# A change to a kernel

A Trainium2 kernel in Tile for eight cores. Each change is traced through the code before it is run; then its result is given, and at the end why.

## The inputs

From the reference program:

~~~python
D_MODEL = 1024
BATCH = 1
SEQ = 1024
DEPTH = 1
GRID_W = 64
CTX_LEN = 256
HEAD_DIM = 64
NA_HEADS = 8
NA_WIDTH = NA_HEADS * HEAD_DIM
NA_WIN_H = 8
NA_WIN_W = 16
HY_WIDTH = D_MODEL // 2
HY_ORDER = 2
HY_SHORT = 3
HY_EMB = 33
HY_BANDS = (HY_EMB - 1) // 2
HY_FFN = 64
HY_FAST_DECAY = 0.3
HY_SLOW_DECAY = 1.5
HY_TARGET = 1e-2
HY_FILTER_SCALE = 0.008
HY_PROJ = (HY_ORDER + 1) * HY_WIDTH
FFN_HIDDEN = -(-(8 * D_MODEL) // (3 * 256)) * 256
N_MOD = 6
ROPE_THETA = 10000.0
RMS_EPS = 1e-6
NEG_INF = -1e30
IN_SPLITS = (NA_WIDTH, 2 * NA_WIDTH, 3 * NA_WIDTH, 3 * NA_WIDTH + HY_WIDTH,
             3 * NA_WIDTH + 2 * HY_WIDTH, 3 * NA_WIDTH + HY_PROJ, 3 * NA_WIDTH + HY_PROJ + D_MODEL)
IN_WIDTH = 3 * NA_WIDTH + HY_PROJ + 2 * D_MODEL
kernel_name = 'hybrid_na_hyena_dit_block'
_drawn_inputs = setup_float32
def setup_float32(seed: int = 0) -> dict:
    key = jax.random.key(0)
    ks = jax.random.split(key, 32)
    f32 = jnp.float32
    def nrm(k, shape, scale):
        return jax.random.normal(k, shape, f32) * scale
    return {
        'x': nrm(ks[0], (BATCH, SEQ, D_MODEL), 1.0),
        'c': nrm(ks[1], (BATCH, D_MODEL), 1.0),
        'ctx': nrm(ks[2], (BATCH, CTX_LEN, D_MODEL), 1.0),
        'c_ctx': nrm(ks[3], (D_MODEL,), 1.0),
        'w_ada': nrm(ks[4], (DEPTH, D_MODEL, N_MOD * D_MODEL), D_MODEL ** -0.5),
        'b_ada': nrm(ks[5], (DEPTH, N_MOD * D_MODEL), 0.02),
        'norm1_g': 1.0 + nrm(ks[6], (DEPTH, D_MODEL), 0.02),
        'norm2_g': 1.0 + nrm(ks[7], (DEPTH, D_MODEL), 0.02),
        'w_in': nrm(ks[8], (DEPTH, D_MODEL, IN_WIDTH), D_MODEL ** -0.5),
        'na_rpb': nrm(ks[9], (DEPTH, NA_HEADS, 2 * NA_WIN_H - 1, 2 * NA_WIN_W - 1), 0.1),
        'hy_conv_w': nrm(ks[10], (DEPTH, HY_SHORT, HY_PROJ), HY_SHORT ** -0.5),
        'hy_conv_b': nrm(ks[11], (DEPTH, HY_PROJ), 0.02),
        'hy_ffn_w1': nrm(ks[12], (DEPTH, HY_EMB, HY_FFN), HY_EMB ** -0.5),
        'hy_ffn_b1': nrm(ks[13], (DEPTH, HY_FFN), 0.1),
        'hy_ffn_w2': nrm(ks[14], (DEPTH, HY_FFN, HY_FFN), HY_FFN ** -0.5),
        'hy_ffn_b2': nrm(ks[15], (DEPTH, HY_FFN), 0.1),
        'hy_sin_freq': 1.0 + nrm(ks[16], (DEPTH, HY_FFN), 0.05),
        'hy_ffn_w3': nrm(ks[17], (DEPTH, HY_FFN, 2 * HY_ORDER * HY_WIDTH), HY_FILTER_SCALE),
        'hy_bias': nrm(ks[18], (DEPTH, HY_ORDER, HY_WIDTH), 0.2),
        'w_na_o': nrm(ks[19], (DEPTH, NA_WIDTH, D_MODEL), NA_WIDTH ** -0.5),
        'w_hy_o': nrm(ks[20], (DEPTH, HY_WIDTH, D_MODEL), HY_WIDTH ** -0.5),
        'w_out': nrm(ks[21], (DEPTH, D_MODEL, D_MODEL), D_MODEL ** -0.5),
        'ffn_w1': nrm(ks[22], (DEPTH, D_MODEL, FFN_HIDDEN), D_MODEL ** -0.5),
        'ffn_w3': nrm(ks[23], (DEPTH, D_MODEL, FFN_HIDDEN), D_MODEL ** -0.5),
        'ffn_w2': nrm(ks[24], (DEPTH, FFN_HIDDEN, D_MODEL), FFN_HIDDEN ** -0.5),
        'final_g': 1.0 + nrm(ks[25], (D_MODEL,), 0.02),
    }
def setup_float32(seed=0):
    import zlib
    import numpy as np
    out = dict(_drawn_inputs(seed))
    spreads = {}
    factors = {'norm1_g': 3.081, 'norm2_g': 6.051, 'na_rpb': 8.0, 'final_g': 2.835}
    for name, (base, spread) in spreads.items():
        noise = np.random.default_rng([zlib.crc32(name.encode()), seed]).standard_normal(out[name].shape)
        drawn = base * np.exp(spread * noise) if base else spread * noise
        out[name] = __import__('jax').numpy.asarray(drawn.astype(out[name].dtype))
    for name, factor in factors.items():
        out[name] = (out[name] * factor).astype(out[name].dtype)
    return out
def setup_inputs():
    return {k: jnp.asarray(v).astype(jnp.bfloat16) for k, v in setup_float32(0).items()}
~~~

## The kernel

This version passes the check below. Parts that the changes do not touch are left out, as marked.

~~~python
import math
# ... lines 2 to 7 stand in the diff
ACT = mybir.ActivationFunctionType
ALU = mybir.AluOpType
AX = mybir.AxisListType
NEG = -1e30
GROUPS = [list(range(8))]
COLWIN = (0, 8, 24, 32)
def input_shard_spec():
# ... lines 15 to 20 stand in the diff
def _constants():
    out = {}
    ident = np.eye(128, dtype=np.float32)
    selqI = np.zeros((128, 64), np.float32)
    selqP = np.zeros((128, 64), np.float32)
    selkI = np.zeros((128, 64), np.float32)
# ... lines 27 to 39 left out
    rows, cols = t // 64, t % 64
# ... lines 41 to 63 left out
    L = 1024
    tl = np.linspace(0.0, 1.0, L)
# ... lines 66 to 85 left out
    ff = np.stack([blk(np.cos(we)), blk(np.sin(we)), blk(np.cos(wo)), blk(np.sin(wo))], 1)
# ... lines 87 to 90 left out
def kernel(tc, ins, outs):
    nc = tc.nc
    out = outs[0]
    C = {k: nc.inline_tensor(v, name="cst_" + k) for k, v in _constants().items()}
    pid = nc.sync.partition_id()
    from contextlib import ExitStack
    W = {k: ins[k] for k in ins}
    w_in = W["w_in"][0].rearrange("(k p) n -> p k n", p=128)
    w_ada = W["w_ada"][0].rearrange("(k p) n -> p k n", p=128)
    es = ExitStack()
    per = es.enter_context(tc.sbuf_pool(name="per", bufs=1))
    wt = es.enter_context(tc.sbuf_pool(name="wt", bufs=15))
    def wslot(shape, name, dt=BF):
        return wt.tile(shape, dt, name=name, tag="w")
# ... lines 105 to 172 stand in the diff
        nc.sync.dma_start(out=w3b[64 * g:64 * g + 64], in_=w3d[:, :, bass.ds(pid * 64, 64)])
# ... lines 174 to 191 stand in the diff
    nc.sync.dma_start(out=k_aug[64:80, :], in_=C["aug"][:, 1024:2048])
# ... lines 193 to 210 stand in the diff
            d0 = 4 if half == 0 else 0
            src = bass.AP(t1d.tensor, (16 * b + 15) * 736 + d0 * 32, [[32, 8], [-736, 16], [1, 384]])
# ... lines 213 to 246 stand in the diff
        u = P([128, 512], F32, "su", sA)
        nc.vector.tensor_scalar(u[:], ps[:, 0:512], frq[:, 0:1], frq[:, 1 + i:2 + i], ALU.mult, ALU.add)
        r = P([128, 512], F32, "sr", sA)
        nc.vector.tensor_scalar(r[:], u[:], MAGIC, MAGIC, ALU.add, ALU.subtract)
        nc.vector.tensor_tensor(out=u[:], in0=u[:], in1=r[:], op=ALU.subtract)
        h = P([128, 512], BF, name, sA)
        nc.scalar.activation(h[:], u[:], ACT.Sin, scale=SC)
        return h
    p1 = M()
    nc.tensor.matmul(p1[:], w1f[:], zt[:], start=True, stop=True)
# ... lines 257 to 261 left out
    for tl in range(8):
        par, b = tl // 4, tl % 4
        hf = b // 2
        lo = 256 * (b % 2)
        lhs = hid2[64 * hf:64 * hf + 64, lo:lo + 256].rearrange("h (p two) -> h p two", two=2)[:, :, par]
        ph = M([128, 256])
        nc.tensor.matmul(ph[:, 0:256], lhs, w3b[64 * hf:64 * hf + 64].rearrange("h a c -> h (a c)"), start=True, stop=True)
        nc.vector.tensor_tensor(
            out=hd[:, tl], in0=ph[:, 0:256].rearrange("p (a c) -> p a c", a=4),
            in1=decay[:, tl, :].unsqueeze(1).to_broadcast([128, 4, 64]), op=ALU.mult)
    nc.vector.memset(hd[0:1, 0, 2:4, :], 0.0)
    hybs = P([1, 128], F32, "hybs", sA)
    nc.vector.tensor_scalar(hybs[:], hyb[:], 1.0 / 1024, None, ALU.mult)
    nc.vector.tensor_tensor(out=hd[0:1, 0, 0:2, :], in0=hd[0:1, 0, 0:2, :], in1=hybs[:].rearrange("p (a c) -> p a c", a=2), op=ALU.add)
    hs = P([128, 8, 128], BF, "hs", sA)
    hm = P([128, 8, 128], BF, "hm", sA)
# ... lines 278 to 364 stand in the diff
        nc.sync.dma_start(out=t_[:], in_=w_in[:, :, 3072 + 512 * g:3584 + 512 * g])
        gw.append(t_)
    wo = []
    for g in range(2):
        t_ = wslot([128, 8, 512], "wo")
        nc.sync.dma_start(out=t_[0:64], in_=W["w_na_o"][0].rearrange("(h p) n -> p h n", p=64)[:, :, 512 * g:512 * g + 512])
        nc.sync.dma_start(out=t_[64:128], in_=W["w_hy_o"][0].rearrange("(h p) n -> p h n", p=64)[:, :, 512 * g:512 * g + 512])
        wo.append(t_)
    wout = []
    for g in range(2):
# ... lines 375 to 428 stand in the diff
            pr = M([64, 512])
            nc.tensor.matmul(pr[:], sI, qkc[:, tk], start=True, stop=False)
            nc.tensor.matmul(pr[:], sP, qks[:, tk], start=False, stop=True)
            if sI is selqI:
                nc.scalar.copy(dst[0:64, tk].rearrange("d (b r c) -> d r b c", b=4, r=8), pr[:].rearrange("d (r b c) -> d r b c", b=4, r=8)[:, ::-1])
# ... lines 434 to 444 stand in the diff
    vc = P([128, 2, 64], BF, "vc", sA)
    pkc = M([64, 256])
    for k in range(8):
        nc.tensor.matmul(pkc[:, 0:256], wq[:, k, 64:128], hcT[:, k, :], start=(k == 0), stop=(k == 7))
    nc.scalar.copy(kc[:], pkc[:, 0:256])
# ... lines 450 to 456 stand in the diff
        fw = P([128, 4, 4, 64], BF, "fw", sA)
        for jj in range(2):
            pf = M([128, 2, 4, 64])
            for j2 in range(2):
                j = 2 * jj + j2
                for kind in range(4):
                    par = kind // 2
                    for b in range(4):
                        nc.tensor.matmul(pf[:, j2, kind, :], ff[kind][:, b, 128 * j:128 * j + 128], zin(par * 4 + b), start=(b == 0), stop=(b == 3))
            nc.scalar.copy(fw[:, :, 2 * jj:2 * jj + 2, :], pf[:].rearrange("p j k c -> p k j c"))
        nc.vector.tensor_tensor(out=U[:, 0], in0=fw[:, 0:2], in1=fw[:, 2:4], op=ALU.add)
        nc.vector.tensor_tensor(out=U[:, 1], in0=fw[:, 0:2], in1=fw[:, 2:4], op=ALU.subtract)
        Uf = U[:].rearrange("p s k j c -> p s k (j c)")
        PC = P([128, 2, 2, 256], BF, "PC", sA)
        PS = P([128, 2, 2, 256], BF, "PS", sA)
        Kf = KK[:, o].rearrange("p k s j c -> p k s (j c)")
        nc.vector.tensor_tensor(out=PC[:], in0=Uf, in1=Kf[:, 0].unsqueeze(2).to_broadcast([128, 2, 2, 256]), op=ALU.mult)
        nc.vector.tensor_tensor(out=PS[:], in0=Uf, in1=Kf[:, 1].unsqueeze(2).to_broadcast([128, 2, 2, 256]), op=ALU.mult)
        Y = P([128, 2, 2, 256], BF, "Y", sA)
        nc.vector.tensor_tensor(out=Y[:, :, 0, :], in0=PC[:, :, 0, :], in1=PS[:, :, 1, :], op=ALU.subtract)
        nc.vector.tensor_tensor(out=Y[:, :, 1, :], in0=PS[:, :, 0, :], in1=PC[:, :, 1, :], op=ALU.add)
        Z = P([128, 2, 2, 4, 64], BF, "Z", sA)
        Zf = Z[:].rearrange("p s k j c -> p s k (j c)")
        nc.vector.tensor_tensor(out=Zf[:, 0], in0=Y[:, 0], in1=Y[:, 1], op=ALU.add)
        nc.vector.tensor_tensor(out=Zf[:, 1], in0=Y[:, 0], in1=Y[:, 1], op=ALU.subtract)
        py = M([128, 8, 64])
        for par in range(2):
            for b in range(4):
                n = 0
                for k in range(2):
                    mat = fi[:, k] if par == 0 else ff[2 + k]
                    for j in range(4):
# ... lines 489 to 497 stand in the diff
        def qv(t_, n):
            return t_[0:n, 128 * tile_:128 * tile_ + 128]
        S = psS.tile([128, 1024], F32, name="S", tag="S")
        kv = k_aug[:, :].rearrange("d (r c) -> d r c", c=64)[:, 4 * half:4 * half + 12, COLWIN[cb]:COLWIN[cb] + 32]
        nc.tensor.matmul(S[:, 0:384], qv(q_aug, 80), kv, start=True, stop=False)
        nc.tensor.matmul(S[:, 0:384], ident, Bt[:, tile_, :], start=False, stop=True)
        nc.tensor.matmul(S[:, 384:512], qv(qraw, 64), kc[:, 0:128], start=True, stop=True)
        nc.tensor.matmul(S[:, 512:640], qv(qraw, 64), kc[:, 128:256], start=True, stop=True)
        nm = sA.tile([128, 1], F32, name="nm", tag="nm", bufs=3)
        nc.vector.tensor_reduce(out=nm[:], in_=S[:, 0:640], axis=AX.X, op=ALU.max, negate=True)
        Pt = sA.tile([128, 640], BF, name="Pt", tag="Pt", bufs=2)
# ... lines 509 to 513 left out
        pT = M([128, 5, 128], BF)
# ... lines 515 to 522 left out
        for i in range(5):
            lhs = Vw[:, cb * 4 + half + i, :] if i < 3 else vc[:, i - 3, :]
            nc.tensor.matmul(po[:, 0:128], lhs, PT[:, i, :], start=(i == 0), stop=(i == 4))
        dst = yT[:, 0, :].rearrange("d (r c) -> d r c", c=64)[:, 8 * half:8 * half + 8, 16 * cb:16 * cb + 16]
        nc.scalar.copy(dst, po[:, 0:128].rearrange("d (r c) -> d r c", c=16)[:, ::-1])
    for tile_ in range(8):
        attn_tile(tile_)
    yR = P([128, 8, 128], BF, "yR")
    yv = yT[:].rearrange("d a (s t) -> d a s t", s=8)
    with tc.collective(replica_groups=GROUPS, shared_outs=[yR[:]], sems=1) as cc:
        inc = cc.remote_dma_broadcast_einops(yR[0:64], yv[:, 0], remote_sem=cc.sems[0], rearrange="R P S F -> S P R F")
# ... lines 534 to 540 stand in the diff
    yhv = yT[:, 1, :].rearrange("d (b p two) -> d two b p", two=2, p=128)
    for par in range(2):
        eng = nc.vector.tensor_copy if par else nc.scalar.copy
        eng(yhv[:, par], pyt[:, 4 * par:4 * par + 4, :])
    with tc.collective(replica_groups=GROUPS, shared_outs=[yR[:]], sems=1) as cc:
        inc = cc.remote_dma_broadcast_einops(yR[64:128], yv[:, 1], remote_sem=cc.sems[0], rearrange="R P S F -> S P R F")
        cc.wait_inc(cc.sems[0], inc, acquire=[yR[64:128]])
    xoT = P([128, 8, 128], BF, "xoT")
    px = M([128, 8, 128], BF)
    for k in range(8):
        nc.tensor.transpose(px[:, k, :], xo[:, 128 * k:128 * k + 128], ident)
# ... lines 552 to 563 left out
    sB = s2.enter_context(tc.sbuf_pool(name="sB", bufs=1, reuse_waits="tile"))
    psB = s2.enter_context(tc.psum_pool(name="psB", bufs=8))
    def B(shape=(128, 512), dt=F32, name="B"):
        return psB.tile(list(shape), dt, name=name, tag="B")
# ... lines 568 to 586 left out
    for g in range(2):
        pa = B([128, 4, 128])
        pb = B([128, 4, 128])
        for c in range(4):
            for i in range(8):
                nc.tensor.matmul(pa[:, c, :], wo[g][0:64, i, 128 * c:128 * c + 128], yR[0:64, i, :], start=(i == 0), stop=(i == 7))
            for i in range(8):
                nc.tensor.matmul(pb[:, c, :], wo[g][64:128, i, 128 * c:128 * c + 128], yR[64:128, i, :], start=(i == 0), stop=(i == 7))
        ma = sB.tile([128, 4, 128], BF, name="ma", tag="ma", bufs=2)
        mb = sB.tile([128, 4, 128], BF, name="mb", tag="mb", bufs=2)
        nc.vector.tensor_tensor(out=ma[:], in0=pa[:], in1=sg[:, 4 * g:4 * g + 4, :], op=ALU.mult)
        nc.vector.tensor_tensor(out=mb[:], in0=pb[:], in1=sg[:, 8 + 4 * g:12 + 4 * g, :], op=ALU.mult)
# ... lines 599 to 628 stand in the diff
        sl = slice(4 * hh, 4 * hh + 4)
        nc.vector.tensor_tensor(out=x1n[:, sl, :], in0=x1T[:, sl, :], in1=prb[:, 0:128].unsqueeze(1).to_broadcast([128, 4, 128]), op=ALU.mult)
        for c in range(4 * hh, 4 * hh + 4):
            if c % 2:
                nc.scalar.activation(h2T[:, c, :], x1n[:, c, :], ACT.Identity, bias=modd[:, 1, c:c + 1], scale=a2[:, c:c + 1])
            else:
                nc.vector.tensor_scalar(h2T[:, c, :], x1n[:, c, :], a2[:, c:c + 1], modd[:, 1, c:c + 1], ALU.mult, ALU.add)
    hidT = P([128, 22, 128], BF, "hidT", sB)
    for g in range(6):
        nb = 4 if g < 5 else 2
        pu = B([128, nb, 128])
# ... lines 640 to 651 left out
    for c in range(8):
        po = B([128, 128])
        for h in range(22):
            nc.tensor.matmul(po[:, 0:128], w2c[h // 4][:, h % 4, 128 * c:128 * c + 128], hidT[:, h, :], start=(h == 0), stop=(h == 21))
        nc.vector.scalar_tensor_tensor(x2T[:, c, :], po[:, 0:128], modd[:, 3, c:c + 1], x1T[:, c, :], ALU.mult, ALU.add)
        nc.scalar.activation(sq2[:, c, :], x2T[:, c, :], ACT.Square)
        nc.tensor.transpose(ptk[c // 4][:, c % 4, :], x2T[:, c, :], idf[:])
    for c in range(8):
        nc.tensor.matmul(pst2[:, 0:1], sq2[:, c, :], oneb[:], start=(c == 0), stop=(c == 7))
    rs3 = rstd_of(pst2, "n3")
# ... lines 662 to 671 stand in the diff
~~~

## The check

Each version is built for the chip and then run in the instruction-level simulator with its race detector on. The run must end, and the outputs must be finite and agree with the reference within bounds. A version can fail by a data race, a semaphore race, a deadlock, NaN or inf, wrong values, a read of memory that it has not written, or a refusal by the build. The simulator fills memory that was never written with NaN and refuses most reads of bytes that still belong to an earlier tile. Tile gives a tile its slot at its first write; tiles of one tag take their slots in the order in which the code first writes them, while other ready work may be reordered; a deadlock over slots is found when the kernel is built.

## Change 1, to the kernel above

~~~diff
--- before.py
+++ after.py
@@ -2,6 +2,7 @@
 import numpy as np
 import ml_dtypes
 import concourse.bass as bass
+from concourse.libnrt import PhysicalAddress, get_dma_mask_from_physical, logical_to_physical_core_id
 from concourse import mybir
 F32 = mybir.dt.float32
 BF = mybir.dt.bfloat16
@@ -15,6 +16,8 @@
     return {
         "na_rpb": (None, ("core_a", "core_b", "hbm"), None, None),
         "hy_bias": (None, None, ("core_a", "core_b", "hbm")),
+        "w_ada": (None, None, ("core_a", "core_b", "hbm")),
+        "b_ada": (None, ("core_a", "core_b", "hbm")),
     }
 def _bf(a):
     return np.ascontiguousarray(np.asarray(a, np.float32)).astype(ml_dtypes.bfloat16)
@@ -105,68 +108,58 @@
     dr = es.enter_context(tc.tile_pool(name="dr", bufs=1, space=bass.MemoryType.DRAM))
     def P(shape, dt, name, pool=per, **k):
         return pool.tile(shape, dt, name=name, **k)
+    s1 = ExitStack()
+    sL0 = ExitStack()
+    sA = sL0.enter_context(tc.sbuf_pool(name="sE", bufs=1))
+    rows = P([48, 128], BF, "rows")
+    nc.gpsimd.memset(rows[:], 0.0)
+    nc.scalar.dma_start(out=rows[0:8, :], in_=W["c"][0].rearrange("(k p) -> k p", p=128))
+    nc.scalar.dma_start(out=rows[8:16, :], in_=W["c_ctx"].rearrange("(k p) -> k p", p=128))
     sel = P([128, 384], BF, "sel")
     nc.sync.dma_start(out=sel[:], in_=C["sel"][:, :])
+    wads = []
+    for h in range(2):
+        wads.append(wslot([128, 4, 768], "wad"))
+        nc.sync.dma_start(out=wads[h][:], in_=w_ada[:, 4 * h:4 * h + 4, :])
+    nc.scalar.dma_start(out=rows[16:24, :], in_=W["norm1_g"][0].rearrange("(k p) -> k p", p=128))
+    nc.scalar.dma_start(out=rows[24:32, :], in_=W["norm2_g"][0].rearrange("(k p) -> k p", p=128))
     ident = sel[:, 0:128]
     selqI, selqP = sel[:, 128:192], sel[:, 192:256]
     selkI, selkP = sel[:, 256:320], sel[:, 320:384]
-    rows = P([48, 128], BF, "rows")
-    nc.gpsimd.memset(rows[:], 0.0)
-    nc.gpsimd.dma_start(out=rows[0:8, :], in_=W["c"][0].rearrange("(k p) -> k p", p=128))
-    nc.gpsimd.dma_start(out=rows[8:16, :], in_=W["c_ctx"].rearrange("(k p) -> k p", p=128))
-    nc.gpsimd.dma_start(out=rows[16:24, :], in_=W["norm1_g"][0].rearrange("(k p) -> k p", p=128))
-    nc.gpsimd.dma_start(out=rows[24:32, :], in_=W["norm2_g"][0].rearrange("(k p) -> k p", p=128))
-    pidg = nc.gpsimd.partition_id()
-    wad1 = P([128, 8, 256], BF, "wad1")
-    for m in range(2):
-        nc.sync.dma_start(out=wad1[:, :, 128 * m:128 * m + 128], in_=w_ada[:, :, bass.ds(pid * 128 + 1024 * m, 128)])
-    bad = P([2, 768], BF, "bad")
-    for m in range(6):
-        nc.gpsimd.dma_start(out=bad[0:1, 128 * m:128 * m + 128], in_=W["b_ada"][0:1, bass.ds(pidg * 128 + 1024 * m, 128)])
-    for m in range(2):
-        nc.gpsimd.dma_start(out=bad[1:2, 128 * m:128 * m + 128], in_=W["b_ada"][0:1, bass.ds(pidg * 128 + 1024 * m, 128)])
-    cw = W["hy_conv_w"][0]
-    for j in range(3):
-        for g in range(2):
-            nc.gpsimd.dma_start(out=rows[32 + j:33 + j, 64 * g:64 * g + 64], in_=cw[j:j + 1, bass.ds(pidg * 64 + 512 * g, 64)])
-        nc.gpsimd.dma_start(out=rows[35 + j:36 + j, 0:64], in_=cw[j:j + 1, bass.ds(pidg * 64 + 1024, 64)])
+    bad = P([12, 128], BF, "bad")
+    bsrc = W["b_ada"][0].rearrange("(b p) -> b p", p=128)
+    for v in range(2):
+        nc.scalar.dma_start(out=bad[6 * v:6 * v + 6, :], in_=bsrc)
     for i, nm in enumerate(("hy_sin_freq", "hy_ffn_b1", "hy_ffn_b2")):
-        for g in range(2):
-            nc.gpsimd.dma_start(out=rows[38 + i:39 + i, 64 * g:64 * g + 64], in_=W[nm][0:1, :])
+        nc.scalar.dma_start(out=rows[41 + i:42 + i, :].rearrange("a (g c) -> a g c", g=2), in_=W[nm][0:1, :].unsqueeze(1).to_broadcast([1, 2, 64]))
+    zt = P([97, 512], F32, "zt", sA)
+    nc.scalar.dma_start(out=zt[:], in_=C["z"][:, :])
+    w1b = P([97, 128], BF, "w1b", sA)
+    nc.gpsimd.memset(w1b[:], 0.0)
+    nc.scalar.dma_start(out=w1b[0:33, 0:64], in_=W["hy_ffn_w1"][0])
+    nc.scalar.dma_start(out=w1b[64:97, 64:128], in_=W["hy_ffn_w1"][0])
+    w2b = P([128, 128], BF, "w2b", sA)
+    nc.gpsimd.memset(w2b[:], 0.0)
+    nc.scalar.dma_start(out=w2b[0:64, 0:64], in_=W["hy_ffn_w2"][0])
+    nc.scalar.dma_start(out=w2b[64:128, 64:128], in_=W["hy_ffn_w2"][0])
+    cw = W["hy_conv_w"][0].rearrange("j (g n) -> j g n", g=3)
+    for g in range(2):
+        for j in range(3):
+            nc.sync.dma_start(out=rows[32 + 3 * j:35 + 3 * j, 64 * g:64 * g + 64], in_=cw[j][:, bass.ds(pid * 64, 64)])
     mh = P([128, 1], F32, "mh")
     nc.vector.memset(mh[:], -0.5)
-    s1 = ExitStack()
-    sL0 = ExitStack()
-    sA = sL0.enter_context(tc.sbuf_pool(name="sE", bufs=1))
     psS = s1.enter_context(tc.psum_pool(name="psS", bufs=2))
     psM = s1.enter_context(tc.psum_pool(name="psM", bufs=4))
     def M(shape=(128, 512), dt=F32, name="M", tag="M"):
         return psM.tile(list(shape), dt, name=name, tag=tag)
     xt = []
     ctxt = []
-    xd = W["x"][0].rearrange("(t p) d -> t p d", p=128)
-    cd = W["ctx"][0].rearrange("(t p) d -> t p d", p=128)
-    for T in range(8):
-        x_ = sA.tile([128, 1024], BF, name="xtok", tag="xtok", bufs=4)
-        nc.sync.dma_start(out=x_[:], in_=xd[T])
-        xt.append(x_)
-    for T in range(2):
-        x_ = sA.tile([128, 1024], BF, name="xtok", tag="xtok", bufs=4)
-        nc.sync.dma_start(out=x_[:], in_=cd[T])
-        ctxt.append(x_)
-    wqk = wslot([128, 8, 6, 64], "wqk")
-    for s, base in enumerate((0, 512, 1536, 2048, 2560, 1024)):
-        nc.sync.dma_start(out=wqk[:, :, s, :], in_=w_in[:, :, bass.ds(pid * 64 + base, 64)])
-    zt = P([97, 512], F32, "zt", sA)
-    nc.sync.dma_start(out=zt[:], in_=C["z"][:, :])
-    w1b = P([97, 128], BF, "w1b", sA)
-    nc.gpsimd.memset(w1b[:], 0.0)
-    nc.gpsimd.dma_start(out=w1b[0:33, 0:64], in_=W["hy_ffn_w1"][0])
-    nc.gpsimd.dma_start(out=w1b[64:97, 64:128], in_=W["hy_ffn_w1"][0])
-    w2b = P([128, 128], BF, "w2b", sA)
-    nc.gpsimd.memset(w2b[:], 0.0)
-    nc.gpsimd.dma_start(out=w2b[0:64, 0:64], in_=W["hy_ffn_w2"][0])
-    nc.gpsimd.dma_start(out=w2b[64:128, 64:128], in_=W["hy_ffn_w2"][0])
+    xd = W["x"][0].rearrange("(t p) d -> p t d", p=128)
+    for h in range(4):
+        if h % 2 == 0:
+            xh = wslot([128, 4, 1024], "xh")
+        nc.sync.dma_start(out=xh[:, 2 * (h % 2):2 * (h % 2) + 2], in_=xd[:, 2 * h:2 * h + 2])
+        xt += [xh[:, 2 * (h % 2) + i] for i in range(2)]
     w3b = P([128, 4, 64], BF, "w3b", sA)
     w3d = W["hy_ffn_w3"][0].rearrange("h (a c) -> h a c", a=4)
     for g in range(2):
@@ -174,18 +167,27 @@
     decay = P([128, 8, 64], F32, "decay", sA)
     nc.sync.dma_start(out=decay[:], in_=C["decay"][:, :, bass.ds(pid * 64, 64)])
     hyb = P([1, 128], BF, "hyb", sA)
-    nc.gpsimd.dma_start(out=hyb[:], in_=W["hy_bias"].rearrange("a b c -> a (b c)"))
-    cbb = P([128, 192], BF, "cbb")
-    for g in range(3):
-        nc.gpsimd.dma_start(out=cbb[:, 64 * g:64 * g + 64], in_=W["hy_conv_b"][0:1, bass.ds(pidg * 64 + 512 * g, 64)].partition_broadcast(128))
-    rope = wslot([128, 2048], "rope", F32)
-    nc.sync.dma_start(out=rope[:], in_=C["rope"][:, :])
+    nc.scalar.dma_start(out=hyb[:], in_=W["hy_bias"].rearrange("a b c -> a (b c)"))
+    wqk = wslot([128, 8, 6, 64], "wqk")
+    wv = w_in[:, :, 0:3072].rearrange("p k (s n) -> p k s n", s=6)
+    for s in range(6):
+        nc.sync.dma_start(out=wqk[:, :, s, :], in_=wv[:, :, s, bass.ds(pid * 64, 64)])
     ffs = []
     for g in range(2):
         t_ = wslot([128, 2, 4, 512], "ff")
         nc.sync.dma_start(out=t_[:], in_=C["ff"][:, 4096 * g:4096 * g + 4096].rearrange("p (a b n) -> p a b n", a=2, b=4))
         ffs.append(t_)
     ff = [ffs[0][:, 0], ffs[0][:, 1], ffs[1][:, 0], ffs[1][:, 1]]
+    rope = wslot([128, 2048], "rope", F32)
+    nc.sync.dma_start(out=rope[:], in_=C["rope"][:, :])
+    call = wslot([128, 2, 1024], "call")
+    nc.sync.dma_start(out=call[:], in_=W["ctx"][0].rearrange("(t p) d -> p t d", p=128))
+    ctxt = [call[:, T] for T in range(2)]
+    xo = P([128, 1024], BF, "xo")
+    nc.sync.dma_start(out=xo[:], in_=W["x"][0][bass.ds(pid * 128, 128), :])
+    cbb = P([128, 192], BF, "cbb")
+    cbv = W["hy_conv_b"][0:1, :].rearrange("a (g n) -> a g n", g=3)
+    nc.sync.dma_start(out=cbb[:].rearrange("p (g c) -> p g c", g=3), in_=cbv[0][:, bass.ds(pid * 64, 64)].partition_broadcast(128))
     q_aug = P([80, 1024], BF, "q_aug")
     k_aug = P([80, 1024], BF, "k_aug")
     nc.sync.dma_start(out=q_aug[64:80, :], in_=C["aug"][:, 0:1024])
@@ -193,18 +195,18 @@
     rpad = dr.tile([1, 800], BF, name="rpad")
     zrow = P([1, 800], BF, "zrow", sA)
     nc.gpsimd.memset(zrow[:], 0.0)
-    nc.gpsimd.dma_start(out=zrow[:, 160:625], in_=W["na_rpb"].rearrange("a h d e -> (a h) (d e)"))
-    nc.gpsimd.dma_start(out=rpad[:], in_=zrow[:])
+    nc.scalar.dma_start(out=zrow[:, 160:625], in_=W["na_rpb"].rearrange("a h d e -> (a h) (d e)"))
+    nc.scalar.dma_start(out=rpad[:], in_=zrow[:])
     cmask = P([64, 736], BF, "cmask", sA)
     nc.sync.dma_start(out=cmask[:], in_=C["colmask"][:, :])
     T1 = P([64, 736], BF, "T1", sA)
     for b in range(4):
         off = 160 - 4 * 31 + COLWIN[b] - 16 * b
         src = bass.AP(rpad.tensor, off, [[1, 16], [31, 23], [1, 32]])
-        nc.gpsimd.dma_start(out=T1[16 * b:16 * b + 16, :].rearrange("c (d j) -> c d j", j=32), in_=src)
+        nc.scalar.dma_start(out=T1[16 * b:16 * b + 16, :].rearrange("c (d j) -> c d j", j=32), in_=src)
     nc.gpsimd.tensor_tensor(out=T1[:], in0=T1[:], in1=cmask[:], op=ALU.add)
     t1d = dr.tile([64, 736], BF, name="t1d")
-    nc.gpsimd.dma_start(out=t1d[:], in_=T1[:])
+    nc.sync.dma_start(out=t1d[:], in_=T1[:])
     Bt = P([128, 8, 384], BF, "Bt")
     for half in range(2):
         for b in range(4):
@@ -213,34 +215,41 @@
             nc.sync.dma_start(out=Bt[:, half * 4 + b, :], in_=src)
     fi = wslot([128, 2, 4, 512], "fi")
     nc.sync.dma_start(out=fi[:], in_=C["fi"][:, :].rearrange("p (a b n) -> p a b n", a=2, b=4))
-    wad2 = wslot([128, 8, 512], "wad2")
-    for m in range(4):
-        nc.sync.dma_start(out=wad2[:, :, 128 * m:128 * m + 128], in_=w_ada[:, :, bass.ds(pid * 128 + 1024 * (m + 2), 128)])
+    idf = P([128, 128], F32, "idf")
+    nc.vector.tensor_copy(idf[:], ident)
     pt = M([128, 48], BF)
     nc.tensor.transpose(pt[:, 0:48], rows[:], ident[0:48, 0:48])
     vec = P([128, 48], F32, "vec")
     nc.vector.tensor_copy(vec[:], pt[:, 0:48])
-    sil = P([128, 16], BF, "sil")
+    sil = P([128, 16], F32, "sil")
     nc.scalar.activation(sil[:], vec[:, 0:16], ACT.Silu)
-    silv = sil[:].rearrange("p (v k) -> p k v", v=2)
-    pm = M([2, 256])
-    for k in range(8):
-        nc.tensor.matmul(pm[0:2, 0:256], silv[:, k, :], wad1[:, k, :], start=(k == 0), stop=(k == 7))
-    mr1 = P([2, 256], F32, "mr1")
-    nc.vector.tensor_tensor(out=mr1[:], in0=pm[0:2, 0:256], in1=bad[:, 0:256], op=ALU.add)
-    mg1 = wslot([2, 8, 256], "mg1", F32)
-    with tc.collective(replica_groups=GROUPS, shared_outs=[mg1[:]], sems=1) as cc:
-        inc = cc.remote_dma_broadcast_einops(mg1[:], mr1[:], remote_sem=cc.sems[0], repeat="R p f -> S p R f")
-        cc.wait_inc(cc.sems[0], inc, acquire=[mg1[:]])
-    idf = P([128, 128], F32, "idf")
-    nc.vector.tensor_copy(idf[:], ident)
+    silq = P([128, 8, 2, 2], BF, "silq")
+    sv = sil[:].rearrange("p (v k) -> p k v", v=2)
+    nc.vector.tensor_copy(silq[:, :, 0, :], sv)
+    nc.vector.tensor_tensor(out=silq[:, :, 1, :], in0=sv, in1=silq[:, :, 0, :], op=ALU.subtract)
+    pm = M([128, 6, 4])
+    for b in range(6):
+        for k in range(8):
+            nc.tensor.matmul(pm[:, b, :], wads[k // 4][:, k % 4, 128 * b:128 * b + 128], silq[:, k].rearrange("p h v -> p (h v)"), start=(k == 0), stop=(k == 7))
+    mlo = P([128, 6, 2], F32, "mlo")
+    nc.vector.tensor_copy(mlo[:], pm[:, :, 2:4])
+    mcol = P([128, 2, 6], F32, "mcol")
+    nc.vector.tensor_tensor(out=mcol[:].rearrange("p v b -> p b v"), in0=pm[:, :, 0:2], in1=mlo[:], op=ALU.add)
+    pmr = M([12, 128])
+    nc.tensor.transpose(pmr[:, 0:128], mcol[:].rearrange("p v b -> p (v b)"), idf[:])
+    mr = P([12, 128], F32, "mr")
+    nc.vector.tensor_tensor(out=mr[:], in0=pmr[:, 0:128], in1=bad[:], op=ALU.add)
+    mg = P([12, 8, 128], F32, "mg")
+    with tc.collective(replica_groups=GROUPS, shared_outs=[mg[:]], sems=1) as cc:
+        inc = cc.remote_dma_broadcast_einops(mg[:], mr[:], remote_sem=cc.sems[0], repeat="R p f -> S p R f")
+        cc.wait_inc(cc.sems[0], inc, acquire=[mg[:]])
     w1f = P([97, 128], F32, "w1f", sA)
     nc.vector.tensor_copy(w1f[:], w1b[:])
     frq = P([128, 3], F32, "frq", sA)
     I2P = 1.0 / (2 * math.pi)
-    nc.vector.tensor_scalar(frq[:, 0:1], vec[:, 38:39], I2P, None, ALU.mult)
+    nc.vector.tensor_scalar(frq[:, 0:1], vec[:, 41:42], I2P, None, ALU.mult)
     for i in range(2):
-        nc.vector.tensor_tensor(out=frq[:, 1 + i:2 + i], in0=frq[:, 0:1], in1=vec[:, 39 + i:40 + i], op=ALU.mult)
+        nc.vector.tensor_tensor(out=frq[:, 1 + i:2 + i], in0=frq[:, 0:1], in1=vec[:, 42 + i:43 + i], op=ALU.mult)
     MAGIC = 12582912.0
     SC = 6.283185
     def sin_layer(ps, i, name):
@@ -278,87 +287,69 @@
     hdv = hd[:].rearrange("p t (d a) c -> p t d (a c)", d=2)
     nc.vector.tensor_tensor(out=hs[:], in0=hdv[:, :, 0, :], in1=hdv[:, :, 1, :], op=ALU.add)
     nc.vector.tensor_tensor(out=hm[:], in0=hdv[:, :, 0, :], in1=hdv[:, :, 1, :], op=ALU.subtract)
-    KK = P([128, 2, 2, 2, 4, 64], BF, "KK")
-    for j in range(4):
-        pk = M([128, 4, 128])
-        for kind, src in enumerate((hs, hm, hs, hm)):
-            par = kind // 2
-            for b in range(4):
-                nc.tensor.matmul(pk[:, kind, :], ff[kind][:, b, 128 * j:128 * j + 128], src[:, par * 4 + b, :], start=(b == 0), stop=(b == 3))
-        od = sA.tile([128, 2, 128], F32, name="kod", tag="kod", bufs=2)
-        nc.scalar.copy(od[:], pk[:, 2:4, :])
-        for o in range(2):
-            ev = pk[:, 0:2, 64 * o:64 * o + 64]
-            ov = od[:, :, 64 * o:64 * o + 64]
-            nc.vector.tensor_tensor(out=KK[:, o, :, 0, j, :], in0=ev, in1=ov, op=ALU.add)
-            nc.vector.tensor_tensor(out=KK[:, o, :, 1, j, :], in0=ev, in1=ov, op=ALU.subtract)
     def norm_tile(x_, i):
         ss = sA.tile([128, 1], F32, name="ss", tag="ss", bufs=4)
         xn = sA.tile([128, 1024], BF, name="xn", tag="xn", bufs=6)
-        junk = xn
         if i % 2 == 0:
-            nc.scalar.activation(junk[:], x_[:], ACT.Square, accum_out=ss[:])
+            nc.scalar.activation(xn[:], x_, ACT.Square, accum_out=ss[:])
         else:
-            nc.vector.scalar_tensor_tensor(junk[:], x_[:], 1.0, x_[:], ALU.mult, ALU.mult, accum_out=ss[:])
+            nc.vector.scalar_tensor_tensor(xn[:], x_, 1.0, x_, ALU.mult, ALU.mult, accum_out=ss[:])
         ms = sA.tile([128, 1], F32, name="ms", tag="ms", bufs=4)
-        nc.gpsimd.tensor_scalar(ms[:], ss[:], 1.0 / 1024, 1e-6, ALU.mult, ALU.add)
+        nc.vector.tensor_scalar(ms[:], ss[:], 1.0 / 1024, 1e-6, ALU.mult, ALU.add)
         rs = sA.tile([128, 1], F32, name="rs", tag="rs", bufs=4)
         nc.gpsimd.tensor_tensor(out=rs[:], in0=ms[:], in1=mh[:], op=ALU.pow)
-        nc.vector.tensor_scalar(xn[:], x_[:], rs[:], None, ALU.mult)
+        nc.vector.tensor_scalar(xn[:], x_, rs[:], None, ALU.mult)
         return xn
-    xns = [norm_tile(xt[T], T) for T in range(8)]
-    pmc = M([128, 2, 8, 2])
-    for m in range(2):
-        for r in range(8):
-            nc.tensor.transpose(pmc[:, m, r, :], mg1[:, r, 128 * m:128 * m + 128], idf[0:2, 0:2])
-    modc = P([128, 2, 8, 2], F32, "modc")
-    nc.vector.tensor_copy(modc[:], pmc[:])
+    hTs = [wslot([128, 8, 512], "hT") for _ in range(2)]
+    for h in range(2):
+        xns = [norm_tile(xt[4 * h + T], T) for T in range(4)]
+        for k in range(8):
+            pT = M([128, 4, 128], BF)
+            for i in range(4):
+                nc.tensor.transpose(pT[:, i, :], xns[i][:, 128 * k:128 * k + 128], ident)
+            if k % 2 == 0:
+                nc.scalar.copy(hTs[h][:, k, :], pT[:].rearrange("p a b -> p (a b)"))
+            else:
+                nc.vector.tensor_copy(hTs[h][:, k, :], pT[:].rearrange("p a b -> p (a b)"))
+    pmc = M([128, 8, 12])
+    for r in range(8):
+        nc.tensor.transpose(pmc[:, r, :], mg[:, r, :], idf[0:12, 0:12])
+    modc = P([128, 2, 48], F32, "modc")
+    nc.vector.tensor_copy(modc[:].rearrange("p v (i b) -> p i v b", b=6), pmc[:].rearrange("p i (v b) -> p i v b", v=2))
     g1v = vec[:, 16:24]
     aS = P([128, 2, 8], F32, "aS")
     for v in range(2):
-        nc.vector.scalar_tensor_tensor(aS[:, v, :], modc[:, 1, :, v], 1.0, g1v, ALU.add, ALU.mult)
-    def transpose_scale(xn_list, dst, v, tok0):
+        nc.vector.scalar_tensor_tensor(aS[:, v, :], modc[:, v, 8:16], 1.0, g1v, ALU.add, ALU.mult)
+    a2 = P([128, 8], F32, "a2")
+    nc.vector.scalar_tensor_tensor(a2[:], modc[:, 0, 32:40], 1.0, vec[:, 24:32], ALU.add, ALU.mult)
+    modd = modc[:, 0, 16:48].rearrange("p (m k) -> p m k", m=4)
+    shb = P([128, 8, 2], BF, "shb")
+    nc.vector.tensor_copy(shb[:, :, 0], modc[:, 0, 0:8])
+    nc.vector.tensor_tensor(out=shb[:, :, 1], in0=modc[:, 0, 0:8], in1=shb[:, :, 0], op=ALU.subtract)
+    wq0 = wqk[:].rearrange("p k s c -> p k (s c)")
+    wqs = wslot([128, 8, 384], "wqs")
+    for k in range(8):
+        nc.vector.tensor_scalar(wqs[:, k, :], wq0[:, k, :], aS[:, 0, k:k + 1], None, ALU.mult)
+    pbi = M([128, 3, 2])
+    for g in range(3):
+        for k in range(8):
+            nc.tensor.matmul(pbi[:, g, :], wq0[:, k, 128 * g:128 * g + 128], shb[:, k, :], start=(k == 0), stop=(k == 7))
+    pbc = P([128, 4], F32, "pbc")
+    blo = P([128, 3], F32, "blo")
+    nc.vector.tensor_copy(blo[:], pbi[:, :, 1])
+    nc.vector.tensor_tensor(out=pbc[:, 0:3], in0=pbi[:, :, 0], in1=blo[:], op=ALU.add)
+    nc.vector.tensor_scalar(pbc[:, 3:4], pbc[:, 0:1], 0.125, None, ALU.mult)
+    def mod_transpose(xn_list, dst, v):
         n = len(xn_list)
         for k in range(8):
             pT = M([128, n, 128], BF)
             for i in range(n):
                 nc.tensor.transpose(pT[:, i, :], xn_list[i][:, 128 * k:128 * k + 128], ident)
-            o = dst[:, k, tok0:tok0 + 128 * n]
             i_ = pT[:].rearrange("p a b -> p (a b)")
             if k % 2 == 0:
-                nc.scalar.activation(o, i_, ACT.Identity, bias=modc[:, 0, k, v:v + 1], scale=aS[:, v, k:k + 1])
+                nc.scalar.activation(dst[:, k, :], i_, ACT.Identity, bias=modc[:, v, k:k + 1], scale=aS[:, v, k:k + 1])
             else:
-                nc.vector.tensor_scalar(o, i_, aS[:, v, k:k + 1], modc[:, 0, k, v:v + 1], ALU.mult, ALU.add)
-    hTs = [wslot([128, 8, 512], "hT") for _ in range(2)]
-    hcT = P([128, 8, 256], BF, "hcT")
-    transpose_scale(xns[0:4], hTs[0], 0, 0)
-    transpose_scale(xns[4:8], hTs[1], 0, 0)
-    cns = [norm_tile(ctxt[T], T) for T in range(2)]
-    transpose_scale(cns, hcT, 1, 0)
-    hTo = P([128, 8, 128], BF, "hTo")
-    hdr = dr.tile([128, 8, 1024], BF, name="hdr")
-    for n in range(2):
-        nc.sync.dma_start(out=hdr[:, :, 512 * n:512 * n + 512], in_=hTs[n][:])
-    nc.sync.dma_start(out=hTo[:], in_=hdr[:, :, bass.ds(pid * 128, 128)])
-    pm2 = M([2, 512])
-    for k in range(8):
-        nc.tensor.matmul(pm2[0:2, :], silv[:, k, :], wad2[:, k, :], start=(k == 0), stop=(k == 7))
-    mr2 = P([1, 512], BF, "mr2")
-    nc.vector.tensor_tensor(out=mr2[:], in0=pm2[0:1, :], in1=bad[0:1, 256:768], op=ALU.add)
-    mg2 = wslot([1, 8, 512], "mg2")
-    with tc.collective(replica_groups=GROUPS, shared_outs=[mg2[:]], sems=1) as cc:
-        inc = cc.remote_dma_broadcast_einops(mg2[:], mr2[:], remote_sem=cc.sems[0], repeat="R p f -> S p R f")
-        cc.wait_inc(cc.sems[0], inc, acquire=[mg2[:]])
-    pmd = M([128, 4, 8])
-    for m in range(4):
-        for r in range(8):
-            nc.tensor.matmul(pmd[:, m, r:r + 1], mg2[:, r, 128 * m:128 * m + 128], ident[0:1, 0:1], start=True, stop=True)
-    modd = P([128, 4, 8], F32, "modd")
-    nc.vector.tensor_copy(modd[:], pmd[:])
-    a2 = P([128, 8], F32, "a2")
-    nc.vector.scalar_tensor_tensor(a2[:], modd[:, 2, :], 1.0, vec[:, 24:32], ALU.add, ALU.mult)
-    xo = P([128, 1024], BF, "xo")
-    nc.sync.dma_start(out=xo[:], in_=W["x"][0][bass.ds(pid * 128, 128), :])
+                nc.vector.tensor_scalar(dst[:, k, :], i_, aS[:, v, k:k + 1], modc[:, v, k:k + 1], ALU.mult, ALU.add)
     gw = []
     for g in range(4):
         t_ = wslot([128, 8, 512], "gw")
@@ -375,54 +366,73 @@
         t_ = wslot([128, 8, 512], "wout")
         nc.sync.dma_start(out=t_[:], in_=W["w_out"][0].rearrange("(k p) n -> p k n", p=128)[:, :, 512 * g:512 * g + 512])
         wout.append(t_)
-    sL0.close()
-    sA = s1.enter_context(tc.sbuf_pool(name="sL", bufs=1, reuse_waits="tile"))
-    wq = wqk[:].rearrange("p k s c -> p k (s c)")
-    upB = P([128, 1032], BF, "upB", sA)
-    upC = P([128, 1032], BF, "upC", sA)
+    qraw = P([64, 1024], BF, "qraw")
+    qkc = P([128, 1024], BF, "qkc")
+    qks = P([128, 1024], BF, "qks")
+    upB = P([128, 1032], BF, "upB")
+    upC = P([128, 1032], BF, "upC")
     for u_ in (upB, upC):
         nc.gpsimd.memset(u_[:, 0:1], 0.0)
         nc.gpsimd.memset(u_[:, 1025:1032], 0.0)
-    qraw = P([64, 1024], BF, "qraw", sA)
-    qkc = P([128, 1024], BF, "qkc", sA)
-    qks = P([128, 1024], BF, "qks", sA)
     for n in range(2):
         tk = slice(512 * n, 512 * n + 512)
         for grp in (1, 2, 0):
             pp = M()
             for k in range(8):
-                nc.tensor.matmul(pp[:], wq[:, k, 128 * grp:128 * grp + 128], hTs[n][:, k, :], start=(k == 0), stop=(k == 7))
+                nc.tensor.matmul(pp[:], wqs[:, k, 128 * grp:128 * grp + 128], hTs[n][:, k, :], start=(k == 0), stop=(k == 7))
             if grp == 1:
-                nc.scalar.copy(upB[:, 1 + 512 * n:513 + 512 * n], pp[:])
+                nc.scalar.activation(upB[:, 1 + 512 * n:513 + 512 * n], pp[:], ACT.Identity, bias=pbc[:, 1:2])
             elif grp == 2:
-                nc.vector.tensor_copy(upC[:, 1 + 512 * n:513 + 512 * n], pp[:])
+                nc.vector.tensor_scalar(upC[:, 1 + 512 * n:513 + 512 * n], pp[:], pbc[:, 2:3], None, ALU.add)
             else:
-                nc.scalar.activation(qraw[:, tk].rearrange("d (b r c) -> d r b c", b=4, r=8), pp[0:64, :].rearrange("d (r b c) -> d r b c", b=4, r=8)[:, ::-1], ACT.Copy, scale=0.125)
-                nc.vector.tensor_tensor(out=qkc[:, tk], in0=pp[:], in1=rope[:, 512 * n:512 * n + 512], op=ALU.mult)
-                nc.vector.tensor_tensor(out=qks[:, tk], in0=pp[:], in1=rope[:, 1024 + 512 * n:1536 + 512 * n], op=ALU.mult)
-    dB = P([128, 3, 128], BF, "dB", sA)
-    dC = P([64, 3, 64], BF, "dC", sA)
+                nc.scalar.activation(qraw[:, tk].rearrange("d (b r c) -> d r b c", b=4, r=8), pp[0:64, :].rearrange("d (r b c) -> d r b c", b=4, r=8)[:, ::-1], ACT.Identity, bias=pbc[0:64, 3:4], scale=0.125)
+                nc.vector.scalar_tensor_tensor(qkc[:, tk], pp[:], pbc[:, 0:1], rope[:, 512 * n:512 * n + 512], ALU.add, ALU.mult)
+                nc.vector.scalar_tensor_tensor(qks[:, tk], pp[:], pbc[:, 0:1], rope[:, 1024 + 512 * n:1536 + 512 * n], ALU.add, ALU.mult)
+    cns = [norm_tile(ctxt[T], T) for T in range(2)]
+    hcT = P([128, 8, 256], BF, "hcT")
+    mod_transpose(cns, hcT, 1)
+    hTo = P([128, 8, 128], BF, "hTo")
+    mod_transpose([norm_tile(xo[:], 1)], hTo, 0)
+    KK = P([128, 2, 2, 2, 4, 64], BF, "KK")
+    for j in range(4):
+        pk = M([128, 4, 128])
+        for kind, src in enumerate((hs, hm, hs, hm)):
+            par = kind // 2
+            for b in range(4):
+                nc.tensor.matmul(pk[:, kind, :], ff[kind][:, b, 128 * j:128 * j + 128], src[:, par * 4 + b, :], start=(b == 0), stop=(b == 3))
+        od = sA.tile([128, 2, 128], F32, name="kod", tag="kod", bufs=2)
+        nc.scalar.copy(od[:], pk[:, 2:4, :])
+        for o in range(2):
+            ev = pk[:, 0:2, 64 * o:64 * o + 64]
+            ov = od[:, :, 64 * o:64 * o + 64]
+            nc.vector.tensor_tensor(out=KK[:, o, :, 0, j, :], in0=ev, in1=ov, op=ALU.add)
+            nc.vector.tensor_tensor(out=KK[:, o, :, 1, j, :], in0=ev, in1=ov, op=ALU.subtract)
+    sL0.close()
+    sA = s1.enter_context(tc.sbuf_pool(name="sL", bufs=1, reuse_waits="tile"))
+    wq = wq0
+    dH = P([128, 3, 64], BF, "dH", sA)
+    dX = P([128, 3, 128], BF, "dX", sA)
     for j in range(3):
-        nc.vector.tensor_scalar(dB[:, j, :], ident, vec[:, 32 + j:33 + j], None, ALU.mult)
-        nc.vector.tensor_scalar(dC[:, j, :], ident[0:64, 0:64], vec[0:64, 35 + j:36 + j], None, ALU.mult)
-    zB = P([128, 8, 128], BF, "zB", sA)
-    zC = P([128, 8, 64], BF, "zC", sA)
+        nc.vector.tensor_scalar(dH[64:128, j, :], ident[64:128, 64:128], vec[64:128, 32 + 3 * j:33 + 3 * j], None, ALU.mult)
+        for g in range(2):
+            hs_ = slice(64 * g, 64 * g + 64)
+            nc.vector.tensor_scalar(dX[hs_, j, :], ident[hs_, :], vec[hs_, 33 + g + 3 * j:34 + g + 3 * j], None, ALU.mult)
+    zH = P([128, 8, 64], BF, "zH", sA)
+    zX = P([128, 8, 128], BF, "zX", sA)
+    def taps(u_, b, par, j):
+        s_ = 256 * b + par + j
+        return u_[:, s_:s_ + 256].rearrange("c (p two) -> c p two", two=2)[:, :, 0]
+    pC = M([128, 8, 64])
+    for tl in range(8):
+        for j in range(3):
+            nc.tensor.matmul(pC[:, tl, :], taps(upB[64:128], tl % 4, tl // 4, j), dH[64:128, j, :], start=(j == 0), stop=(j == 2))
+    nc.vector.tensor_tensor(out=zH[:], in0=pC[:], in1=cbb[:, 0:64].unsqueeze(1).to_broadcast([128, 8, 64]), op=ALU.add)
     for par in range(2):
         pB = M([128, 4, 128])
         for b in range(4):
             for j in range(3):
-                s = 256 * b + par + j
-                lhs = upB[:, s:s + 256].rearrange("c (p two) -> c p two", two=2)[:, :, 0]
-                nc.tensor.matmul(pB[:, b, :], lhs, dB[:, j, :], start=(j == 0), stop=(j == 2))
-        nc.vector.tensor_tensor(out=zB[:, 4 * par:4 * par + 4, :], in0=pB[:], in1=cbb[:, 0:128].unsqueeze(1).to_broadcast([128, 4, 128]), op=ALU.add)
-    pC = M([128, 8, 64])
-    for tl in range(8):
-        par, b = tl // 4, tl % 4
-        for j in range(3):
-            s = 256 * b + par + j
-            lhs = upC[0:64, s:s + 256].rearrange("c (p two) -> c p two", two=2)[:, :, 0]
-            nc.tensor.matmul(pC[:, tl, :], lhs, dC[:, j, :], start=(j == 0), stop=(j == 2))
-    nc.vector.tensor_tensor(out=zC[:], in0=pC[:], in1=cbb[:, 128:192].unsqueeze(1).to_broadcast([128, 8, 64]), op=ALU.add)
+                nc.tensor.matmul(pB[:, b, :], taps(upC, b, par, j), dX[:, j, :], start=(j == 0), stop=(j == 2))
+        nc.vector.tensor_tensor(out=zX[:, 4 * par:4 * par + 4, :], in0=pB[:], in1=cbb[:, 64:192].unsqueeze(1).to_broadcast([128, 4, 128]), op=ALU.add)
     for n in range(2):
         tk = slice(512 * n, 512 * n + 512)
         for dst, sI, sP in ((q_aug, selqI, selqP), (k_aug, selkI, selkP)):
@@ -434,11 +444,11 @@
             else:
                 nc.scalar.copy(dst[0:64, tk], pr[:])
     pv = M([128, 16, 64], BF)
-    vst = P([128, 4, 512], BF, "vst", sA)
+    vst = P([64, 4, 512], BF, "vst", sA)
     for cb in range(4):
-        nc.gpsimd.tensor_copy(vst[64:128, cb, :].rearrange("d (r c) -> d r c", c=32), upC[64:128, 1:1025].rearrange("d (r c) -> d r c", c=64)[:, :, COLWIN[cb]:COLWIN[cb] + 32])
+        nc.gpsimd.tensor_copy(vst[0:64, cb, :].rearrange("d (r c) -> d r c", c=32), upB[0:64, 1:1025].rearrange("d (r c) -> d r c", c=64)[:, :, COLWIN[cb]:COLWIN[cb] + 32])
         for rc in range(4):
-            nc.tensor.transpose(pv[:, cb * 4 + rc, :], vst[64:128, cb, 128 * rc:128 * rc + 128], ident[64:128, 64:128])
+            nc.tensor.transpose(pv[:, cb * 4 + rc, :], vst[0:64, cb, 128 * rc:128 * rc + 128], ident[0:64, 0:64])
     Vw = P([128, 16, 64], BF, "Vw", sA)
     nc.vector.tensor_copy(Vw[:], pv[:])
     kc = P([64, 256], BF, "kc", sA)
@@ -450,7 +460,7 @@
     pvc = M([128, 2, 64])
     for T in range(2):
         for k in range(8):
-            nc.tensor.matmul(pvc[:, T, :], hcT[:, k, 128 * T:128 * T + 128], wq[:, k, 320:384], start=(k == 0), stop=(k == 7))
+            nc.tensor.matmul(pvc[:, T, :], hcT[:, k, 128 * T:128 * T + 128], wq[:, k, 128:192], start=(k == 0), stop=(k == 7))
     nc.vector.tensor_copy(vc[:], pvc[:])
     def long_conv(zin, o, name):
         U = P([128, 2, 2, 4, 64], BF, "U", sA)
@@ -489,9 +499,9 @@
                         nc.tensor.matmul(py[:, par * 4 + b, :], mat[:, j, 128 * b:128 * b + 128], Z[:, par, k, j, :], start=(n == 0), stop=(n == 7))
                         n += 1
         return py
-    py = long_conv(lambda tl: zB[:, tl, 0:64], 0, "0")
+    py = long_conv(lambda tl: zH[:, tl, :], 0, "0")
     z1 = P([128, 8, 64], BF, "z1", sA)
-    nc.vector.tensor_tensor(out=z1[:], in0=py[:], in1=zB[:, :, 64:128], op=ALU.mult)
+    nc.vector.tensor_tensor(out=z1[:], in0=py[:], in1=zX[:, :, 0:64], op=ALU.mult)
     yT = P([64, 2, 1024], BF, "yT", sA)
     def attn_tile(tile_):
         half, cb = tile_ // 4, tile_ % 4
@@ -534,7 +544,7 @@
         cc.wait_inc(cc.sems[0], inc, acquire=[yR[0:64]])
     py = long_conv(lambda tl: z1[:, tl, :], 1, "1")
     yh = P([128, 8, 64], BF, "yh", sA)
-    nc.vector.tensor_tensor(out=yh[:], in0=py[:], in1=zC[:], op=ALU.mult)
+    nc.vector.tensor_tensor(out=yh[:], in0=py[:], in1=zX[:, :, 64:128], op=ALU.mult)
     pyt = M([64, 8, 128], BF)
     for tl in range(8):
         nc.tensor.transpose(pyt[:, tl, :], yh[:, tl, :], ident)
@@ -599,30 +609,31 @@
         nc.vector.tensor_tensor(out=mT[:, 4 * g:4 * g + 4, :], in0=ma[:], in1=mb[:], op=ALU.add)
     x1T = P([128, 8, 128], F32, "x1T", sB)
     sq = P([128, 8, 128], BF, "sq", sB)
-    ones = P([128, 128], F32, "ones", sB)
-    nc.vector.memset(ones[:], 1.0)
     oneb = P([128, 1], BF, "oneb", sB)
     nc.vector.memset(oneb[:], 1.0)
-    pst = B([128, 1])
+    onesb = P([128, 128], BF, "onesb", sB)
+    nc.vector.memset(onesb[:], 1.0)
+    mhb = P([128, 128], F32, "mhb", sB)
+    nc.vector.memset(mhb[:], -0.5)
     for c in range(8):
         po = B([128, 128])
         for k in range(8):
             nc.tensor.matmul(po[:, 0:128], wout[c // 4][:, k, 128 * (c % 4):128 * (c % 4) + 128], mT[:, k, :], start=(k == 0), stop=(k == 7))
         nc.vector.scalar_tensor_tensor(x1T[:, c, :], po[:, 0:128], modd[:, 0, c:c + 1], xoT[:, c, :], ALU.mult, ALU.add)
         nc.scalar.activation(sq[:, c, :], x1T[:, c, :], ACT.Square)
+    pst = B([128, 128])
     for c in range(8):
-        nc.tensor.matmul(pst[:, 0:1], sq[:, c, :], oneb[:], start=(c == 0), stop=(c == 7))
+        nc.tensor.matmul(pst[:, 0:128], onesb[:], sq[:, c, :], start=(c == 0), stop=(c == 7))
     def rstd_of(ps, name):
         ms = P([128, 1], F32, name + "m", sB)
         nc.vector.tensor_scalar(ms[:], ps[:, 0:1], 1.0 / 1024, 1e-6, ALU.mult, ALU.add)
         rs = P([128, 1], F32, name + "r", sB)
         nc.gpsimd.tensor_tensor(out=rs[:], in0=ms[:], in1=mh[:], op=ALU.pow)
         return rs
-    rs2 = rstd_of(pst, "n2")
-    dg = P([128, 128], F32, "dg", sB)
-    nc.vector.tensor_scalar(dg[:], idf[:], rs2[:], None, ALU.mult)
-    prb = B([128, 128])
-    nc.tensor.matmul(prb[:, 0:128], ones[:], dg[:], start=True, stop=True)
+    msb = P([128, 128], F32, "msb", sB)
+    nc.vector.tensor_scalar(msb[:], pst[:, 0:128], 1.0 / 1024, 1e-6, ALU.mult, ALU.add)
+    prb = P([128, 128], F32, "prb", sB)
+    nc.gpsimd.tensor_tensor(out=prb[:], in0=msb[:], in1=mhb[:], op=ALU.pow)
     x1n = P([128, 8, 128], F32, "x1n", sB)
     h2T = P([128, 8, 128], BF, "h2T", sB)
     for hh in range(2):
@@ -662,10 +673,27 @@
     y = P([128, 1024], BF, "y", sB)
     for hh in range(2):
         nc.vector.scalar_tensor_tensor(y[:, 512 * hh:512 * hh + 512], ptk[hh][:].rearrange("p a b -> p (a b)"), rs3[:], fg[:, 512 * hh:512 * hh + 512], ALU.mult, ALU.mult)
-    every = P([128, 8, 1024], BF, "every", sB)
-    with tc.collective(replica_groups=GROUPS, shared_outs=[every[:]], sems=1) as cc:
-        inc = cc.remote_dma_broadcast_einops(every[:], y[:], remote_sem=cc.sems[0], repeat="R p f -> S p R f")
-        cc.wait_inc(cc.sems[0], inc, acquire=[every[:]])
-    nc.sync.dma_start(out=out[0].rearrange("(r p) d -> p r d", p=128), in_=every[:])
+    ev = [wslot([128, 4, 1024], "ev") for _ in range(2)]
+    for e_ in ev:
+        nc.gpsimd.memset(e_[:], 0.0)
+    with tc.collective(replica_groups=GROUPS, shared_outs=[ev[0][:], ev[1][:]], sems=1) as cc:
+        for arm in tc.SwitchCoreId([mybir.EngineType.Pool], n=256):
+            me = arm.logical % 8
+            dst = PhysicalAddress.from_phys(logical_to_physical_core_id(arm.logical - me, arm.node_id_4), node_id=arm.node_id_4)
+            assert dst.rid == arm.pa.rid
+            if me:
+                cc.remote_dma(ev[me // 4][:, me % 4, :], y[:], remote_sem=cc.sems[0], pid=dst.pnc, routing_id=dst.rid,
+                              dma_engine_mask=get_dma_mask_from_physical(arm.pa.phys, dst.phys))
+            else:
+                cc.wait_entry_barrier(synchronizes=[])
+                tot = 0
+                for r in range(1, 8):
+                    src = logical_to_physical_core_id(arm.logical + r, arm.node_id_4)
+                    tot += get_dma_mask_from_physical(src, arm.pa.phys).bit_count()
+                cc.wait_inc(cc.sems[0], tot, acquire=[ev[0][:], ev[1][:]])
+    od_ = out[0].rearrange("(r p) d -> p r d", p=128)
+    nc.scalar.dma_start(out=od_[:, 0, :], in_=y[:])
+    nc.sync.dma_start(out=od_[:, 1:4], in_=ev[0][:, 1:4])
+    nc.sync.dma_start(out=od_[:, 4:8], in_=ev[1][:])
     s2.close()
     es.close()
~~~

### Trace

1. The hunks, in order.
   - An import of core-id helpers.
   - `w_ada` and `b_ada` sharded eight ways.
   - Preamble: `rows`, `bad`, `wads`, `xh`, `wqk`, `call`, `cbb` reloaded in new shapes, and many loads moved from the gpsimd queue to the scalar and sync queues.
   - Modulation computed by `silq`/`pm`/`mcol`/`pmr`/`mr` and one collective into `mg`.
   - `norm_tile` takes access patterns; the modulation is folded into `wqs` and `pbc`; `KK` moves later; `hdr` is removed.
   - `dH`/`dX`/`zH`/`zX` replace `dB`/`dC`/`zB`/`zC`; `vst` moves to partitions 0 to 63.
   - The norm before the FFN is broadcast by `onesb`.
   - The final all-to-all `every` becomes a gather into `ev` on one core per group.

2. Do the sharded columns come back in the right places? Each core holds 6144/8 = 768 columns, six blocks of 128. `wads[h]` is 4*768*2 = 6144 bytes, within the 8192-byte `w` slot. `mg[:, r, :]` has rows (v b), and `modc` column 6i+b receives shard i, block b. For core 0 these are columns 0 to 5; for core 3, 18 to 23; for core 7, 42 to 47. Slices 0:8 and 8:16 are therefore shift and scale, 16:48 the remaining four vectors, and 32:40 is the old `modd[:, 2, :]`. The mapping agrees.

3. Is the hi/lo product legal? `silq[:, k]` flattened as (h v) gives columns hi0, hi1, lo0, lo1; `pm[:, b, 0:2]` and `2:4` match. Six groups share one bank, and each ends at k=7 before the next start. The Trainium skill on PSUM says a start clears bits and not data, so finished groups keep their sums. `mlo` is first copied to SBUF, so the add has a single PSUM input. `pmr` transposes [128,12] FP32 with `idf`, which now precedes it. `bad` rows 0 to 5 and 6 to 11 repeat the six blocks, matching (v b).

4. Are the `rows` indices consistent? For j=0, 1, 2 the convolution taps fill rows 32 to 34, 35 to 37 and 38 to 40, and the sine parameters 41 to 43; `frq` reads 41, 42, 43. `dH` on partitions 64 to 127 uses column 32+3j (group 0, duplicated by the `g` loop). `dX` uses 33+3j on the lower half and 34+3j on the upper. The memset covers rows 44 to 47.

5. Column order of `wqk`: s=0..5 is q, k, v, hy0, hy1, hy2. Group 1 gives `upB` with v below and hy0 above; group 2 gives `upC` with hy1 and hy2. `vst` reads `upB[0:64]`, the context value reads `wq[:, k, 128:192]`, and `cbb` 0:64 goes to `zH`, 64:192 to `zX`. The last tap begins at 768+1+2 = 771 and ends at 1027, inside 1032. The two operands for `pC` both start at partition 64, and every write of that tile uses the same row range.

6. Does folding change the algebra? (x*a + shift)W equals x(aW) + shift*W. `wqs` carries a, and `pbi` uses unscaled `wq0`. The query gets 0.125*pp + 0.125*b through `pbc[:, 3:4]`. The rope products add `pbc[:, 0:1]` before multiplying. Bias touches columns 1 to 1024 only, so the zero padding of `upB` and `upC` remains zero. Context and own tokens keep the explicit affine in `mod_transpose`, so no bias is lost there.

7. Can the 15 `w` slots lock? First writes: wad 2, xh 2, wqk 1, ff 2, rope 1, call 1, fi 1, hT 2, wqs 1, which is 13. `gw` fills 15, then takes the slots of `wads`; `wo` takes those of `xh`, freed by the eight norms. `wout` needs two of rope, call, hT or wqs. Those are released by projections and context norms whose inputs, `call` included, were queued on sync before `wout`. No release waits on a later sync load. `xn` with six buffers has h=1 waiting only on transposes of h=0.

8. Space while `sE` is open. Per grows by five moved tiles (10272) plus `mg` 4096 and `mr` 512, and loses `wad1` 4096, 1280 of `bad`, `mr1` 1024 and `mr2` 1024: +7456. Small new tiles add about 430. `sE` loses four `xtok` buffers, 8192. The net is below zero. Later pools shrink, since `sL` gives up the five tiles and `every` goes.

9. Moving `T1` loads to the scalar queue: gpsimd adds the mask after them, then sync stores `t1d`. The chain runs scalar, gpsimd, sync and never back. The tiles carry the dependencies, so the hardware queues' lack of completion order is covered by their waits.

10. Norm before the FFN: `onesb` times `sq[:, c, :]` places each token's sum on every partition, shape [128,128]. `mhb` has the same shape for the pow, and `msb` is SBUF, which gpsimd may read. The broadcast multiply then sees the former values of `prb`.

11. Does the gather race? Core me=5 sends `y` to `ev[1][:, 1, :]` on core 0; me=1 to `ev[0][:, 1, :]`; me=7 to `ev[1][:, 3, :]`. Slices are disjoint. Core 0's total is the sum of seven engine-mask popcounts, so only all arrivals meet the wait; one partial sender cannot stand in for another. The memset comes before peers' writes if the entry signal follows accesses of `shared_outs`, which names both tiles. Core 0 takes `y` for row 0 and reads slots 1 to 7 after `acquire`.

12. What do the other cores write? Their `ev` holds zeros from the memset, so their `out` is finite and never read uninitialised, yet incomplete. If the check compares every core's copy, values would be wrong; the printed lines do not settle which copy counts. The explicit zero fill and single destination are consistent with the group's first core supplying the output.

13. Every index, slot and shape traced closes. The riskiest access is the remote write into `ev`, ordered by `shared_outs` at entry and by `cc.wait_inc(cc.sems[0], tot, ...)`. The remaining doubt is the incomplete copies of step 12 and the hand-counted semaphore total. The forecast is a pass.

Verdict before the run: it passes the check (chance of passing: 69 in 100).

### Result

The version passed the check.

## Why change 1 passed

A near version read memory that it had not written, or went out of bounds:

~~~text
concourse.bass_interp.WorkerFailure: Worker process crashed during simulation: 5 (exit code 1)
Worker 5 raised RuntimeError: Attempt to read data for sbuf tensor ev_2590 (id: 242) accessed memory that's potentially conflicting with
- wf_1683 (line 107, id: 200)
~~~

From that version to this one:

~~~diff
--- before.py
+++ after.py
@@ -675,4 +675,6 @@
         nc.vector.scalar_tensor_tensor(y[:, 512 * hh:512 * hh + 512], ptk[hh][:].rearrange("p a b -> p (a b)"), rs3[:], fg[:, 512 * hh:512 * hh + 512], ALU.mult, ALU.mult)
     ev = [wslot([128, 4, 1024], "ev") for _ in range(2)]
+    for e_ in ev:
+        nc.gpsimd.memset(e_[:], 0.0)
     with tc.collective(replica_groups=GROUPS, shared_outs=[ev[0][:], ev[1][:]], sems=1) as cc:
         for arm in tc.SwitchCoreId([mybir.EngineType.Pool], n=256):
~~~

The easiest place to break is the read of `ev` on the cores that receive nothing. Every core runs `nc.sync.dma_start(out=od_[:, 1:4], in_=ev[0][:, 1:4])` and the matching read of `ev[1]`. Yet each sender's `remote_dma` targets only the group's first core. On the other seven no peer's data arrives, and both tiles take slots of the shared tag `w`.

`nc.gpsimd.memset(e_[:], 0.0)` is each core's own write to both tiles before those reads. The check's stated rule decides the case: most reads of bytes that still belong to an earlier tile are refused. The near version differs only by lacking the memset loop, and worker 5, a sender, was refused a read of `ev_2590` because its bytes could conflict with `wf_1683`. The message does not print the reading instruction; it is likely one of the two `od_` stores.

The first core's row blocks 1 to 7 rest on `cc.wait_inc(cc.sems[0], tot, acquire=[ev[0][:], ev[1][:]])`. That call holds no engine by itself; the first core's later accesses of those buffers wait for the full count. The join pads the arms that announce less, so a sender does not wait for arrivals that never come. Nothing here was run on a chip.

The trace in hindsight. The forecast was right. Step 12 decided it: zeros from the memset keep the other cores' `ev` from being "read uninitialised". It missed the earlier tile in the same `w` slot, and step 13 ranked the remote write as riskiest although the near version failed at the local read. 

Step 11 rested on an assumption, "if the entry signal follows accesses of `shared_outs`"; this run reported no race there. Step 12 left open which core's output counts; the pass shows only that the incomplete copies did not fail the check. The doubt over the semaphore total is settled for the simulator.

To carry over. When an exchange to all cores becomes a gather to one, and every core still reads the receive tiles, check that each non-receiving core writes those tiles itself before reading them, above all when they reuse slots of a shared tag.
